# Prologue RMS statistic taken from token-major x with an accumulating Square, then spread over partitions by a diagonal matmul; row-table loads moved to the ScalarE queue

A Trainium2 kernel in raw Bass, reviewed for correctness before it was run.

## The reference

~~~python
import math
import jax, jax.numpy as jnp
from jax import lax
import numpy as np
D_MODEL = 2048
BATCH = 1
SEQ = 256
DEPTH = 2
CHUNK = 64
N_MIXERS = 2
N_A = (DEPTH + 1) // 2
N_B = DEPTH // 2
RMS_EPS = 1e-6
A_HEAD = 64
A_HEADS = D_MODEL // A_HEAD
A_DECAY_LORA = max(32, int(round(1.8 * D_MODEL ** 0.5 / 32)) * 32)
A_AAA_LORA = max(32, int(round(1.8 * D_MODEL ** 0.5 / 32)) * 32)
A_MV_LORA = max(32, int(round(1.3 * D_MODEL ** 0.5 / 32)) * 32)
A_GATE_LORA = max(32, int(round(0.6 * D_MODEL ** 0.8 / 32)) * 32)
A_GN_EPS = A_HEAD * 1e-5
B_HEADS = 16
B_HEAD_DIM = 128
B_KV_RANK = 512
B_IDX_HEADS = 8
B_IDX_DIM = 128
TOPK_MAX = 256
Q_BLOCK = 128
B_Q_W = B_HEADS * B_HEAD_DIM
B_QI_W = B_IDX_HEADS * B_IDX_DIM
B_IN_W = B_Q_W + B_KV_RANK + B_QI_W + B_IDX_DIM + B_IDX_HEADS
B_SCALE = B_HEAD_DIM ** -0.5
B_IDX_W_SCALE = (B_IDX_HEADS ** -0.5) * (B_IDX_DIM ** -0.5)
D_FF = ((8 * D_MODEL // 3 + 255) // 256) * 256
kernel_name = 'hybrid_rwkv7_dsa_adaln_encoder'
def _rmsnorm(x):
    xf = x.astype(jnp.float32)
    return (xf * lax.rsqrt(jnp.mean(xf * xf, axis=-1, keepdims=True) + RMS_EPS)).astype(x.dtype)
def _modulate(x, shift, scale):
    return _rmsnorm(x) * (1 + scale[:, None, :]) + shift[:, None, :]
def _rwkv7_scan(r, w, k, v, kk, a):
    B, T, H, N = r.shape
    def step(S, inp):
        r_t, w_t, k_t, v_t, kk_t, a_t = inp
        sa = jnp.einsum('bhij,bhj->bhi', S, -kk_t)
        S = (S * w_t[:, :, None, :]
             + sa[..., None] * (kk_t * a_t)[:, :, None, :]
             + v_t[..., None] * k_t[:, :, None, :])
        y = jnp.einsum('bhij,bhj->bhi', S, r_t)
        return S, y
    xs = tuple(jnp.moveaxis(t, 1, 0) for t in (r, w, k, v, kk, a))
    S0 = jnp.zeros((B, H, N, N), jnp.float32)
    _, ys = lax.scan(step, S0, xs)
    return jnp.moveaxis(ys, 0, 1)
def _rwkv7_mixer(h, v_first, mu, w_rkv, w0, w1, w2, a0, a1, a2, g1, g2,
                 k_k, k_a, r_k, ln_w, ln_b, w_o, vres):
    B, T, D = h.shape
    f32 = jnp.float32
    h_prev = jnp.pad(h, ((0, 0), (1, 0), (0, 0)))[:, :T]
    dx = h_prev - h
    xr, xw, xk, xv, xa, xg = (h + dx * mu[i] for i in range(6))
    r = xr @ w_rkv[0]
    k = xk @ w_rkv[1]
    v = xv @ w_rkv[2]
    w_log = -jax.nn.softplus(-(w0 + jnp.tanh(xw @ w1) @ w2).astype(f32)) - 0.5
    decay = jnp.exp(-jnp.exp(w_log))
    if vres is None:
        v_first = v
    else:
        v0, v1, v2 = vres
        v = v + (v_first - v) * jax.nn.sigmoid(v0 + (xv @ v1) @ v2)
    a = jax.nn.sigmoid((a0 + (xa @ a1) @ a2).astype(f32))
    g = jax.nn.sigmoid(xg @ g1) @ g2
    def heads(t):
        return t.astype(f32).reshape(B, T, A_HEADS, A_HEAD)
    kk = heads(k * k_k)
    kk = kk / jnp.maximum(jnp.linalg.norm(kk, axis=-1, keepdims=True), 1e-12)
    k = k.astype(f32) * (1 + (a - 1) * k_a)
    r_h, k_h, v_h, w_h, a_h = heads(r), heads(k), heads(v), heads(decay), heads(a)
    y = _rwkv7_scan(r_h, w_h, k_h, v_h, kk, a_h)
    mean = jnp.mean(y, axis=-1, keepdims=True)
    var = jnp.mean(jnp.square(y - mean), axis=-1, keepdims=True)
    y = ((y - mean) * lax.rsqrt(var + A_GN_EPS)).reshape(B, T, D) * ln_w + ln_b
    bonus = jnp.sum(r_h * k_h * r_k, axis=-1, keepdims=True) * v_h
    y = (y + bonus.reshape(B, T, D)) * g
    return y.astype(h.dtype) @ w_o, v_first
def _dsa_mixer(h, w_in, kv_norm, kidx_norm, w_uk, w_uv, w_o):
    B, T, D = h.shape
    f32 = jnp.float32
    proj = h @ w_in
    q, c_kv, q_idx, k_idx, w_idx = jnp.split(
        proj, [B_Q_W, B_Q_W + B_KV_RANK, B_Q_W + B_KV_RANK + B_QI_W,
               B_Q_W + B_KV_RANK + B_QI_W + B_IDX_DIM], axis=-1)
    q = q.reshape(B, T, B_HEADS, B_HEAD_DIM)
    c_kv = _rmsnorm(c_kv) * kv_norm
    q_idx = q_idx.reshape(B, T, B_IDX_HEADS, B_IDX_DIM)
    k_idx = _rmsnorm(k_idx) * kidx_norm
    w_idx = w_idx * B_IDX_W_SCALE
    topk = min(TOPK_MAX, T // 4)
    nb = T // Q_BLOCK
    key_pos = jnp.arange(T, dtype=jnp.int32)
    q_pos = key_pos.reshape(nb, Q_BLOCK)
    def to_blocks(t):
        return jnp.moveaxis(t.reshape((B, nb, Q_BLOCK) + t.shape[2:]), 1, 0)
    def block(args):
        q_b, qi_b, wi_b, pos_b = args
        limit = (pos_b // CHUNK + 1) * CHUNK
        rel = jnp.maximum(jnp.einsum('bqhd,bsd->bqhs', qi_b, k_idx), 0)
        score = jnp.einsum('bqh,bqhs->bqs', wi_b, rel).astype(f32)
        admissible = key_pos[None, :] < limit[:, None]
        score = jnp.where(admissible[None], score, -jnp.inf)
        _, sel = lax.top_k(score, topk)
        valid = sel < limit[None, :, None]
        ckv_sel = jax.vmap(lambda kv, ix: kv[ix])(c_kv, sel)
        q_lat = jnp.einsum('bqhd,hdc->bqhc', q_b, w_uk)
        logits = jnp.einsum('bqhc,bqkc->bqhk', q_lat, ckv_sel).astype(f32) * B_SCALE
        logits = jnp.where(valid[:, :, None, :], logits, -jnp.inf)
        p = jax.nn.softmax(logits, axis=-1).astype(h.dtype)
        o_lat = jnp.einsum('bqhk,bqkc->bqhc', p, ckv_sel)
        o = jnp.einsum('bqhc,hcd->bqhd', o_lat, w_uv)
        return o.reshape(B, Q_BLOCK, B_Q_W)
    o = lax.map(block, (to_blocks(q), to_blocks(q_idx), to_blocks(w_idx), q_pos))
    o = jnp.moveaxis(o, 0, 1).reshape(B, T, B_Q_W)
    return o @ w_o
def _swiglu(h, w1, w3, w2):
    return (jax.nn.silu(h @ w1) * (h @ w3)) @ w2
def setup_inputs(seed: int = 0) -> dict:
    key = jax.random.key(seed)
    ks = iter(jax.random.split(key, 40))
    def nrm(shape, scale):
        return scale * jax.random.normal(next(ks), shape, jnp.float32)
    def unif(shape, lo, hi):
        return jax.random.uniform(next(ks), shape, jnp.float32, lo, hi)
    D = D_MODEL
    n_res = N_A - 1
    return {
        'x': nrm((BATCH, SEQ, D), 1.0),
        'c': nrm((BATCH, D), 1.0),
        'ada_w': nrm((DEPTH, D, 6 * D), D ** -0.5),
        'ada_b': nrm((DEPTH, 6 * D), 0.02),
        'a_mu': unif((N_A, 6, D), 0.0, 1.0),
        'a_w_rkv': nrm((N_A, 3, D, D), D ** -0.5),
        'a_w0': unif((N_A, D), -6.0, -1.0),
        'a_w1': nrm((N_A, D, A_DECAY_LORA), D ** -0.5),
        'a_w2': nrm((N_A, A_DECAY_LORA, D), 0.1 * A_DECAY_LORA ** -0.5),
        'a_a0': nrm((N_A, D), 0.1),
        'a_a1': nrm((N_A, D, A_AAA_LORA), D ** -0.5),
        'a_a2': nrm((N_A, A_AAA_LORA, D), 0.5 * A_AAA_LORA ** -0.5),
        'a_v0': nrm((n_res, D), 0.1),
        'a_v1': nrm((n_res, D, A_MV_LORA), D ** -0.5),
        'a_v2': nrm((n_res, A_MV_LORA, D), 0.5 * A_MV_LORA ** -0.5),
        'a_g1': nrm((N_A, D, A_GATE_LORA), D ** -0.5),
        'a_g2': nrm((N_A, A_GATE_LORA, D), A_GATE_LORA ** -0.5),
        'a_k_k': 0.85 + nrm((N_A, D), 0.05),
        'a_k_a': 1.0 + nrm((N_A, D), 0.05),
        'a_r_k': nrm((N_A, A_HEADS, A_HEAD), 0.1),
        'a_ln_w': 1.0 + nrm((N_A, D), 0.05),
        'a_ln_b': nrm((N_A, D), 0.02),
        'a_w_o': nrm((N_A, D, D), D ** -0.5),
        'b_w_in': nrm((N_B, D, B_IN_W), D ** -0.5),
        'b_kv_norm': 1.0 + nrm((N_B, B_KV_RANK), 0.05),
        'b_kidx_norm': 1.0 + nrm((N_B, B_IDX_DIM), 0.05),
        'b_w_uk': nrm((N_B, B_HEADS, B_HEAD_DIM, B_KV_RANK), B_KV_RANK ** -0.5),
        'b_w_uv': nrm((N_B, B_HEADS, B_KV_RANK, B_HEAD_DIM), B_KV_RANK ** -0.5),
        'b_w_o': nrm((N_B, B_Q_W, D), B_Q_W ** -0.5),
        'f_w1': nrm((DEPTH, D, D_FF), D ** -0.5),
        'f_w3': nrm((DEPTH, D, D_FF), D ** -0.5),
        'f_w2': nrm((DEPTH, D_FF, D), D_FF ** -0.5),
        'final_norm': 1.0 + nrm((D,), 0.05),
    }
def reference(x, c, ada_w, ada_b, a_mu, a_w_rkv, a_w0, a_w1, a_w2, a_a0, a_a1, a_a2,
              a_v0, a_v1, a_v2, a_g1, a_g2, a_k_k, a_k_a, a_r_k, a_ln_w, a_ln_b, a_w_o,
              b_w_in, b_kv_norm, b_kidx_norm, b_w_uk, b_w_uv, b_w_o,
              f_w1, f_w3, f_w2, final_norm):
    mod_all = jnp.einsum('bd,lde->lbe', jax.nn.silu(c), ada_w) + ada_b[:, None, :]
    v_first = None
    for i in range(DEPTH):
        shift1, scale1, gate1, shift2, scale2, gate2 = jnp.split(mod_all[i], 6, axis=-1)
        h = _modulate(x, shift1, scale1)
        j = i // N_MIXERS
        if i % N_MIXERS == 0:
            vres = None if j == 0 else (a_v0[j - 1], a_v1[j - 1], a_v2[j - 1])
            y, v_first = _rwkv7_mixer(h, v_first, a_mu[j], a_w_rkv[j], a_w0[j], a_w1[j], a_w2[j],
                                      a_a0[j], a_a1[j], a_a2[j], a_g1[j], a_g2[j],
                                      a_k_k[j], a_k_a[j], a_r_k[j], a_ln_w[j], a_ln_b[j],
                                      a_w_o[j], vres)
        else:
            y = _dsa_mixer(h, b_w_in[j], b_kv_norm[j], b_kidx_norm[j], b_w_uk[j], b_w_uv[j], b_w_o[j])
        x = x + gate1[:, None, :] * y
        h = _modulate(x, shift2, scale2)
        x = x + gate2[:, None, :] * _swiglu(h, f_w1[i], f_w3[i], f_w2[i])
    return _rmsnorm(x) * final_norm
_drawn_inputs = setup_inputs
def setup_inputs(seed=0):
    import zlib
    import numpy as np
    out = dict(_drawn_inputs(seed))
    spreads = {}
    factors = {'a_w1': 6.82, 'a_w2': 7.269, 'a_ln_b': 5.277, 'b_kv_norm': 3.98, 'b_kidx_norm': 3.303}
    for name, (base, spread) in spreads.items():
        noise = np.random.default_rng([zlib.crc32(name.encode()), seed]).standard_normal(out[name].shape)
        drawn = base * np.exp(spread * noise) if base else spread * noise
        out[name] = __import__('jax').numpy.asarray(drawn.astype(out[name].dtype))
    for name, factor in factors.items():
        out[name] = (out[name] * factor).astype(out[name].dtype)
    return out
~~~

## The kernel before

This version passed the check below.

Parts that the change does not touch are left out, as marked.

~~~python
from contextlib import ExitStack
import concourse.bass as bass
from concourse import mybir
P = 128
T = 256
D = 2048
KT = D // P
FF = 5632
FT = FF // P
HD = 64
C = 64
NC = T // C
COLS = 256
UK = 4
UNIT = UK * COLS
RAW, SPL = 8, 4
EARLY = 8
ADA_W, ADA_FIRST = 512, 48
DEC = -0.6065306597126334
NEG = -3.0e38
TAKEN = -3.3e38
BAR = -1.0e30
TOPK = 64
HEADS, KVR, IH = 16, 512, 8
IDX_SCALE = (IH ** -0.5) * (128 ** -0.5)
ATT_SCALE = 128 ** -0.5
RMS_EPS = 1e-6
GN_EPS = HD * 1e-5
F32 = mybir.dt.float32
F32R = mybir.dt.float32r
ALU = mybir.AluOpType
ACT = mybir.ActivationFunctionType
AX = mybir.AxisListType.X
MUL, ADD, SUB, MAX = ALU.mult, ALU.add, ALU.subtract, ALU.max
PV_MU, PV_W0, PV_A0, PV_KK, PV_KA, PV_RK, PV_LNW, PV_LNB, PV_FN = 0, 96, 112, 128, 144, 160, 176, 192, 208
PV_ADA, PV_KVN, PV_KIN, PV_N = 224, 416, 420, 421
LINEAR_ARMED = ("group_taken0", "group_taken1", "hidden", "hid_lo")
PROLOGUE_ONLY = ("c_loaded", "rows_loaded", "x_loaded", "made", "first_vector", "first_scalar", "first_tensor", "part_added", "row_out", "first_loaded0", "first_loaded1",
                 "first_loaded2", "first_loaded3", "first_loaded4", "first_loaded5")
BESIDE_MIXING = ("ada_loaded0", "ada_loaded1", "ada_summed", "ada_added", "mod_ready")
ARMED = frozenset(LINEAR_ARMED)
def one(name):
    return 1 if name in ARMED else 0
def chunks(ap):
    return ap.rearrange("p (c t) -> p c t", c=NC)
class Evac:
    has_pool, by_tile = False, False
    def __init__(self, prog):
        self.p = prog
        self.c0 = prog.cgs
        self.small = prog.small
    def dve_start(self, dve):
        pass
    def dve_end(self, dve):
        pass
    def act(self, act, i, g, used):
        self.small_out(act, i, g, used)
    def small_out(self, act, i, g, used):
        p = self.p
        act.wait_ge(p.s("unit_used"), i * 8 + used)
        act.wait_ge(p.s(f"group_taken{g}"), i + (self.c0 + 1))
        p.nc.scalar.activation(self.small[:, g], p.ps[:, 2 * g:2 * g + 2, T:2 * T], ACT.Copy).then_inc(p.s(f"small_out{g}"), 1)
    def halves_added(self, dve, i, g, out):
        p = self.p
        dve.wait_ge(p.s(f"small_out{g}"), i + (self.c0 + 1))
        p.nc.vector.tensor_tensor(out, p.ps[:, 2 * g:2 * g + 2, 0:T], self.small[:, g], ADD).then_inc(p.s(f"group_taken{g}"), 1)
class Normed:
    def __init__(self, prog, shift, scale):
        self.p, self.shift, self.scale = prog, shift, scale
        self.n0, self.t0, self.a0 = prog.norms, prog.normed, KT * prog.acts
# ... lines 71 to 78 left out
    def dve_head(self, dve):
        for piece in (self.shift, self.scale):
            self.p.mod_wait(dve, piece)
        dve.wait_ge(self.p.s("x_added"), self.x0)
        dve.wait_ge(self.p.s("rstd"), self.n0 + 1)
    def first(self, dve, k):
        p = self.p
# ... lines 86 to 90 left out
    def high(self, act, k):
        p = self.p
        act.wait_ge(p.s("normed"), self.t0 + k + 1)
        at = 16 * self.shift + k
        p.nc.scalar.activation(p.act_hi[:, k, :], p.nt[:, k % 4, :], ACT.Identity, bias=p.mod[:, at:at + 1]).then_inc(p.s("act_hi"), 1)
    def low(self, dve, k):
        p = self.p
# ... lines 98 to 101 left out
class Mixed:
# ... lines 103 to 113 left out
    def m1(self, act, k, c):
# ... lines 115 to 117 left out
        p.nc.scalar.activation(p.m1[:, c % 2:c % 2 + 1, :], p.hpad[:, bass.ds(k, 1), 1:T + 1], ACT.Copy,
                               scale=p.omu[:, bass.ds(k + 16 * self.mu, 1)]).then_inc(p.s("mix_m1"), 1)
    def mix(self, dve, k, c, out):
        p = self.p
# ... lines 122 to 124 left out
    def copy(self, act, k, c):
        p = self.p
        act.wait_ge(p.s("mixed"), k + (self.m0 + 1))
        p.nc.scalar.activation(self.hi[:, bass.ds(k, 1), :], p.mixf[:, c:c + 1, :], ACT.Copy).then_inc(p.s("act_hi"), 1)
    def first(self, dve, k):
        if k >= 4:
# ... lines 131 to 156 left out
class MixedWhole:
# ... lines 158 to 160 left out
    def act_one(self, act, mu, k, step, c):
        p = self.p
        act.wait_ge(p.s("mixed"), step + (self.m0 - 1))
        p.nc.scalar.activation(p.m1[:, c % 2:c % 2 + 1, :], p.hpad[:, bass.ds(k, 1), 1:T + 1], ACT.Copy,
                               scale=p.omu[:, bass.ds(k + 16 * mu, 1)]).then_inc(p.s("mix_m1"), 1)
    def dve_one(self, dve, mu, tiles, k, step, c):
        p = self.p
# ... lines 168 to 199 left out
class AddGated(Evac):
    def __init__(self, prog, gate, squares=False, sigmoids=False):
        super().__init__(prog)
        self.sigmoids = sigmoids
# ... lines 204 to 218 left out
    def act(self, act, i, g, used):
# ... lines 220 to 224 left out
        if not (isinstance(i, int) and i * 2 + self.d0 + g == 0):
            act.wait_ge(p.s("square_added"), i * 2 + (self.d0 + g))
        p.nc.scalar.activation(p.tmp[:], p.x[:, bass.ds(i * 4 + 2 * g, 2), :], ACT.Square).then_inc(p.s("squared"), 1)
    def dve(self, dve, i, g, used):
        p = self.p
# ... lines 230 to 236 left out
        if self.squares:
            dve.wait_ge(p.s("squared"), i * 2 + (self.q0 + g + 1))
            if not (isinstance(i, int) and i * 2 + self.d0 + g == 0):
                dve.wait_ge(p.s("square_added"), i * 2 + (self.d0 + g))
            p.nc.vector.tensor_tensor(p.sqacc[:], p.sqacc[:], p.tmp[:], ADD).then_inc(p.s("square_added"), 1)
    def norm_tables(self):
        if self.sigmoids:
            self.p.nc.scalar.preload_act_table_set("natural_log_exp_and_others")
    def last_act(self, act):
        p = self.p
        act.wait_ge(p.s("square_added"), self.d0 + 7)
        for b in range(2):
            act.wait_ge(p.s("x_added"), self.g0 + 8 + b)
            p.nc.scalar.activation(p.tmp[:, b, :], p.x[:, 4 * self.n - 2 + b, :], ACT.Square).then_inc(p.s("squared"), 1)
        act.sem_inc(p.s("small_out1"), 1)
        act.sem_inc(p.s("group_taken1"), 1)
# ... lines 253 to 264 left out
class Glu(Evac):
# ... lines 266 to 269 left out
    def act(self, act, i, g, used):
        p, nc, s = self.p, self.p.nc, self.p.s
        self.small_out(act, i, g, used)
        if g == 0:
            act.wait_ge(s("group_taken0"), i + (self.c0 + 2))
            act.wait_ge(s("hidden"), i + (self.c + 1))
            nc.scalar.activation(p.sig[:], p.sgt[:], ACT.Sigmoid).then_inc(s("sigmoid"), 1)
        else:
            act.wait_ge(s("hidden"), i + (self.c + 2))
            nc.scalar.activation(p.hid_hi[:, bass.ds(i * 2, 2), :], p.hf[:], ACT.Copy).then_inc(s("hid_hi"), 1)
    def dve(self, dve, i, g, used):
        p, nc, s = self.p, self.p.nc, self.p.s
# ... lines 282 to 284 left out
        else:
            dve.wait_ge(s("sigmoid"), i + (self.c + 1))
            nc.vector.tensor_tensor(p.sgt[:], p.sgt[:], p.sig[:], MUL).then_inc(s("silu"), 1)
            dve.wait_ge(s("hid_lo"), i + (self.c + 1))
# ... lines 289 to 318 left out
GROUPS_LAST = Order((0, 4, 1, 5, 2, 6, 3, 7))
ENTRY = Order((0, 1, 2, 4, 5, 6, 3, 7))
# ... lines 321 to 600 left out
class Loras:
# ... lines 602 to 605 left out
    def __init__(self, prog, following):
# ... lines 607 to 612 left out
        I = prog.i
# ... lines 614 to 640 left out
    def take(self, act, n):
# ... lines 642 to 645 left out
        if q == 2:
            nc.scalar.activation(self.out(q, t), o, ACT.Copy).then_inc(s("lora_taken"), 1)
            return
        for b in range(2):
# ... lines 650 to 652 left out
    def scalar(self, act):
# ... lines 654 to 660 left out
        act.wait_ge(s("lora_in"), 3)
        nc.scalar.activation(p.lhid[0:96, 1, :], ps[0:96, 5, 0:T], ACT.Copy).then_inc(s("lora_taken"), 1)
        act.wait_ge(s("ada_added"), p.rows_before_mixing)
        for n in range(self.taken_first):
# ... lines 665 to 711 left out
                k0 = (u - units[0]) * kt
                if n == 1:
                    pe.wait_ge(s("mixed"), self.mixed.m0 + k0 + kt)
                else:
                    pe.wait_ge(s("mixed"), self.m0 + 2 * (k0 + kt) - (2 if n == 0 else 0))
                for b, bank in enumerate(banks):
                    width = min(cols, P)
                    for kk in range(kt):
                        last = nc.tensor.matmul(ps[0:width, bank, 0:T], w[:, kk, b * P:b * P + width], p.lmix[n][:, k0 + kk, :],
                                                start=k0 + kk == 0, stop=k0 + kk == KT - 1)
                last.then_inc(s("native_used"), 1)
            pe.wait_ge(s("native_used"), self.n0 + units[-1] + 1)
            pe.sem_inc(s("lora_in"), 1)
        for g in range(2):
            pe.wait_ge(s(f"group_taken{g}"), self.c0 + 1)
        for n in range(self.taken_first):
            self.product(pe, n)
class Prologue:
    has_pool = True
    slots = 6
    rows_bank, sums_bank = (7, 5, 7, 5), 4
    units = [(q, piece, kk) for q in range(4) for kk in range(4) for piece in range(2)]
    last = 2
    vector_done = dict(silu=0, tables=1, x_odd=6, one_more=10, normed=14, h_odd=30)
    scalar_done = dict(sigmoid=0, x_even=1, squared=5, h_even=21)
    ident_made, all_made = 8, 37
    tables = [(0, 96, PV_MU), (1, 128, PV_W0), (2, 96, PV_ADA), (3, 96, PV_ADA + 96), (4, 5, PV_KVN)]
    def __init__(self, prog, mixed, first):
        self.p, self.mixed, self.first_phase = prog, mixed, first
        prog.norms += 1
        prog.ada_sums += 4
        I = prog.i
        rows = [(0, (0, 96), I["a_mu"][0].rearrange("m (k c) -> (m k) c", c=P))]
        for n, name in enumerate(("a_w0", "a_a0", "a_k_k", "a_k_a", "a_r_k", "a_ln_w", "a_ln_b", "final_norm")):
            a = I[name]
            if name == "a_r_k":
                a = a[0].rearrange("(k h) c -> k (h c)", h=2)
            elif name == "final_norm":
                a = a.rearrange("(k c) -> k c", c=P)
            else:
                a = a[0].rearrange("(k c) -> k c", c=P)
            rows.append((1, (16 * n, 16 * n + 16), a))
        for layer in range(2):
            rows.append((2 + layer, (0, 96), I["ada_b"][layer].rearrange("(k c) -> k c", c=P)))
        rows.append((4, (0, 4), I["b_kv_norm"][0].rearrange("(k c) -> k c", c=P)))
        rows.append((4, (4, 5), I["b_kidx_norm"]))
        self.rows = rows
    def after_vector(self, eng, what, n):
        eng.wait_ge(self.p.s("first_vector"), self.vector_done[what] + n)
    def after_scalar(self, eng, what, n):
        eng.wait_ge(self.p.s("first_scalar"), self.scalar_done[what] + n)
    def after_turn(self, eng, n):
        eng.wait_ge(self.p.s("first_tensor"), 1 + n)
    def after_part(self, eng, n):
        if n % 2 == 0:
            eng.wait_ge(self.p.s("part_added"), 4 * (n // 2 + 1))
        else:
            eng.wait_ge(self.p.s("first_tensor"), 9 + n // 2 + 1 + 8 * (n >= 3) + 8 * (n >= 5))
    def after_square(self, eng, k):
        eng.wait_ge(self.p.s("first_tensor"), 9 + (1 if k < 8 else 2) + k + 1)
    def pe_wait(self, pe, tiles):
        self.mixed.pe_wait(pe, tiles)
    def sync(self, sp):
        p, s, I = self.p, self.p.s, self.p.i
        view = I["ada_w"][0].rearrange("(p k) n -> p k n", k=KT)
        sp.dma_start(p.sc[:], I["c"].rearrange("b (p k) -> p (b k)", k=KT)).then_inc(s("c_loaded"), 16)
        for t, (r0, r1), a in self.rows:
            sp.dma_start(p.prow[r0:r1, t, :], a).then_inc(s("rows_loaded"), 16)
        sp.dma_start(p.xin[:], I["x"][0].rearrange("(a p) d -> p a d", p=P)).then_inc(s("x_loaded"), 16)
        for n, (q, piece, kk) in enumerate(self.units):
            if n == len(self.units) - self.last:
                for u in range(4):
                    p.load_unit(sp, u, self.first_phase["source"](0, u))
            if n >= self.slots:
                self.after_part(sp, n - self.slots)
            at = piece * D + q * 512
            sp.dma_start(p.first_ring[n % self.slots].rearrange("p (k n) -> p k n", k=4),
                         view[:, 4 * kk:4 * kk + 4, at:at + 512]).then_inc(s(f"first_loaded{n % self.slots}"), 16)
        for u in range(4, RAW):
            p.load_unit(sp, u, self.first_phase["source"](0, u))
    def pool(self, pool):
        p, nc, s = self.p, self.p.nc, self.p.s
        p.arm(pool, LINEAR_ARMED)
        count = [0]
        def made(ins):
            ins.then_inc(s("made"), 1)
            count[0] += 1
        def wait():
            pool.wait_ge(s("made"), count[0])
        for t, v in ((p.ident, 0.0), (p.ones, 1.0), (p.blk, 0.0)):
            made(nc.gpsimd.memset(t[:], v))
        for n, v in enumerate((RMS_EPS, GN_EPS, 8 * 0.6931471805599453, 0.0)):
# ... lines 804 to 824 left out
        select(q["A2"][:], p.blk[:], ALU.is_gt, 0, [[-1, P]], 1)
        select(q["A1"][:], q["A2"][:], ALU.is_gt, 0, [[-1, P]], 1)
        within(q["A1"], 32)
        made(nc.gpsimd.tensor_tensor(q["A2"][:], q["A2"][:], q["A1"][:], SUB))
        wait()
        select(q["D"][:], q["A1"][:], ALU.is_gt, 0, [[-1, P]], 1)
        within(q["D"], 16)
        made(nc.gpsimd.tensor_tensor(q["A1"][:], q["A1"][:], q["D"][:], SUB))
        wait()
        select(q["Xd"][:], q["B"][:], ALU.is_gt, 0, [[1, P]], -1)
        within(q["Xd"], 16)
        made(nc.gpsimd.tensor_tensor(p.ident64[:], p.ident[:, 0:HD], p.ident[:, HD:P], ADD))
        made(nc.gpsimd.memset(p.carry[:], 1.0))
        for n in ("Xd", "D", "A1", "A2", "B", "F", "E"):
            to = dict(Xd=p.m_XE[:, 0], E=p.m_XE[:, 1], B=p.m_BF[:, 0], F=p.m_BF[:, 1], A1=p.m_A[:, 0],
                      A2=p.m_A[:, 1], D=p.m_D[:])[n]
            made(nc.gpsimd.tensor_tensor(to, q[n][:, 0:HD], q[n][:, HD:P], ADD))
        wait()
        made(nc.gpsimd.memset(chunks(p.carry[:])[:, :, 0:1], 0.0))
        made(nc.gpsimd.tensor_scalar(p.minus64[:], p.ident64[:], -1.0, None, MUL))
        made(nc.gpsimd.tensor_scalar(p.centre64[:], p.ident64[:], -1.0 / HD, None, ADD))
        assert count[0] == self.all_made
    def scalar(self, act):
        p, nc, s, ps = self.p, self.p.nc, self.p.s, self.p.ps
        act.wait_ge(s("c_loaded"), 16)
        nc.scalar.activation(p.tmp[:, 0, 0:KT], p.sc[:], ACT.Sigmoid).then_inc(s("first_scalar"), 1)
        nc.scalar.preload_act_table_set("natural_log_exp_and_others")
        for n in range(4):
            self.after_turn(act, 2 * n + 1)
            nc.scalar.activation(p.x[:, 4 * n:4 * n + 2, :], ps[:, (2 * n) % 4, :].rearrange("p (m t) -> p m t", m=2),
                                 ACT.Copy).then_inc(s("first_scalar"), 1)
        self.after_vector(act, "silu", 1)
        self.after_scalar(act, "x_even", 4)
        self.after_vector(act, "x_odd", 4)
        for k in range(KT):
            if k >= 2:
                self.after_square(act, k - 2)
            nc.scalar.activation(p.tmp[:, k % 2, :], p.x[:, k, :], ACT.Square).then_inc(s("first_scalar"), 1)
        p.rstd_from_sums(act, 0)
        for q in range(3):
            self.quarter_act(act, q)
    def quarter_act(self, act, q):
        p, nc, s, m = self.p, self.p.nc, self.p.s, self.mixed
        if q < 3:
            self.row_out(act, q)
        self.after_vector(act, "normed", KT)
        act.wait_ge(s("mod_ready"), q + 1)
        for k in (4 * q, 4 * q + 2):
            nc.scalar.activation(p.hpad[:, k, 1:T + 1], p.hpad[:, k, 1:T + 1], ACT.Identity, scale=p.mod[:, 16 + k:17 + k],
                                 bias=p.mod[:, k:k + 1]).then_inc(s("first_scalar"), 1)
        for k in range(4 * q, 4 * q + 4):
            if k % 2:
                self.after_vector(act, "h_odd", k // 2 + 1)
            else:
                self.after_scalar(act, "h_even", k // 2 + 1)
            m.m1(act, k, k)
            if k > 4 * q:
                m.copy(act, k - 1, (k - 1) % 4)
        m.copy(act, 4 * q + 3, 3)
    def vector(self, dve):
        p, nc, s, ps = self.p, self.p.nc, self.p.s, self.p.ps
        self.after_scalar(dve, "sigmoid", 1)
        nc.vector.tensor_tensor(p.sc[:], p.sc[:], p.tmp[:, 0, 0:KT], MUL).then_inc(s("first_vector"), 1)
        self.after_turn(dve, 0)
        for n, (t, r, at) in enumerate(self.tables):
            nc.vector.tensor_copy(p.pv[:, at:at + r], ps[:, 4 + n // 4, (n % 4) * P:(n % 4) * P + r]).then_inc(s("first_vector"), 1)
        for n in range(4):
            self.after_turn(dve, 2 * n + 2)
            nc.vector.tensor_copy(p.x[:, 4 * n + 2:4 * n + 4, :],
                                  ps[:, (2 * n + 1) % 4, :].rearrange("p (m t) -> p m t", m=2)).then_inc(s("first_vector"), 1)
        self.after_vector(dve, "tables", 5)
        nc.vector.tensor_scalar(p.omu[:], p.pv[:, PV_MU:PV_MU + 96], -1.0, 1.0, MUL, ADD)
        nc.vector.tensor_scalar(p.omka[:], p.pv[:, PV_KA:PV_KA + 16], -1.0, 1.0, MUL, ADD)
        for piece in range(1, 12, 3):
            at = slice(PV_ADA + 16 * piece, PV_ADA + 16 * piece + 16)
            nc.vector.tensor_scalar(p.pv[:, at], p.pv[:, at], 1.0, None, ADD).then_inc(s("first_vector"), 1)
        self.after_vector(dve, "one_more", 4)
        nc.vector.memset(p.hpad[:, :, 0:1], 0.0)
        for n in range(0, 6, 2):
            self.add_part(dve, n)
        self.after_scalar(dve, "x_even", 4)
        dve.wait_ge(s("rstd"), 1)
        for k in range(KT):
            nc.vector.tensor_tensor(p.hpad[:, k, 1:T + 1], p.x[:, k, :], p.rstd[:], MUL).then_inc(s("first_vector"), 1)
        dve.wait_ge(s("made"), self.all_made)
        for n in range(6, 8, 2):
            self.add_part(dve, n)
        for q in range(3):
            self.add_part(dve, 8 * q + 8)
            self.quarter_dve(dve, q)
            for n in range(8 * q + 10, min(8 * q + 16, len(self.units) - self.last), 2):
                self.add_part(dve, n)
    def add_part(self, dve, n):
        p, nc, s = self.p, self.p.nc, self.p.s
        q, piece, kk = self.units[n]
# ... lines 920 to 922 left out
        for r in range(4):
            at = p.first_ring[slot][:, r * 512:(r + 1) * 512]
            scale = p.sc[:, 4 * kk + r:4 * kk + r + 1]
            if kk == 0 and r == 0:
                self.after_vector(dve, "silu", 1)
                nc.vector.tensor_scalar(acc, at, scale, None, MUL).then_inc(s("part_added"), 1)
            else:
                dve.wait_ge(s("part_added"), row + r)
                nc.vector.scalar_tensor_tensor(acc, at, scale, acc, MUL, ADD).then_inc(s("part_added"), 1)
    def quarter_dve(self, dve, q):
        p, nc, s, m = self.p, self.p.nc, self.p.s, self.mixed
# ... lines 934 to 943 left out
        for k in (4 * q + 1, 4 * q + 3):
            nc.vector.tensor_scalar(p.hpad[:, k, 1:T + 1], p.hpad[:, k, 1:T + 1], p.mod[:, 16 + k:17 + k], p.mod[:, k:k + 1], MUL,
                                    ADD).then_inc(s("first_vector"), 1)
        for k in range(4 * q, 4 * q + 4):
            m.first(dve, k)
# ... lines 949 to 951 left out
    def part(self, pe, n):
# ... lines 953 to 955 left out
        if kk == 0:
            self.after_vector(pe, "tables", 5)
            if q >= 2:
                pe.wait_ge(s("row_out"), q - 1)
        pe.wait_ge(s(f"first_loaded{slot}"), 16 * (n // self.slots + 1))
        for r in range(4):
            last = nc.tensor.matmul(p.ps[0:1, self.rows_bank[q], :], p.sc[:, 4 * kk + r:4 * kk + r + 1],
                                    p.first_ring[slot][:, r * 512:(r + 1) * 512], start=kk == 0 and r == 0, stop=kk == 3 and r == 3)
        last.then_inc(s("first_tensor"), 1)
    def row_out(self, act, q):
        p = self.p
        self.after_part(act, 8 * q + 7)
        if q:
            act.wait_ge(p.s("ada_summed"), q)
        p.nc.scalar.activation(p.stg[1][0:1].rearrange("p a t -> p (a t)"), p.ps[0:1, self.rows_bank[q], :], ACT.Copy).then_inc(p.s("row_out"), 1)
    def sums(self, pe, q):
        p, nc, s = self.p, self.p.nc, self.p.s
        row = p.stg[1][0:1].rearrange("p a t -> p (a t)")
        self.after_part(pe, 8 * q + 6)
        if q:
            pe.wait_ge(s("mod_ready"), q)
        for m in range(4):
            nc.tensor.matmul(p.ps[:, self.sums_bank, m:m + 1], p.ada_acc[:, q * 512 + m * P:q * 512 + (m + 1) * P], p.ones[:, 0:1],
                             start=True, stop=True)
        pe.wait_ge(s("row_out"), q + 1)
        for m in range(4):
            last = nc.tensor.matmul(p.ps[:, self.sums_bank, 4 + m:5 + m], row[:, m * P:(m + 1) * P], p.ones[0:1, 0:1], start=True, stop=True)
        last.then_inc(s("ada_summed"), 1)
    def squares(self, pe, ks):
        p, nc, s = self.p, self.p.nc, self.p.s
        for k in ks:
            self.after_scalar(pe, "squared", k + 1)
            nc.tensor.matmul(p.ps[:, 6, 0:T], p.ones[:], p.tmp[:, k % 2, :], start=k == 0,
                             stop=k == KT - 1).then_inc(s("first_tensor"), 1)
    def tensor(self, pe):
        p, nc, s, ps = self.p, self.p.nc, self.p.s, self.p.ps
        pe.wait_ge(s("made"), self.ident_made)
        pe.wait_ge(s("rows_loaded"), 16 * len(self.rows))
        for n, (t, r, at) in enumerate(self.tables):
            last = nc.tensor.transpose(ps[:, 4 + n // 4, (n % 4) * P:(n % 4) * P + r], p.prow[0:r, t, :], p.ident[0:r, 0:r])
        last.then_inc(s("first_tensor"), 1)
        pe.wait_ge(s("x_loaded"), 16)
        for n in range(8):
            if n >= 4:
                if n % 2 == 0:
                    self.after_scalar(pe, "x_even", n // 2 - 1)
                else:
                    self.after_vector(pe, "x_odd", n // 2 - 1)
            for mm in range(2):
                for a in range(2):
                    last = nc.tensor.transpose(ps[:, n % 4, (2 * mm + a) * P:(2 * mm + a + 1) * P],
                                               p.xin[:, a, (2 * n + mm) * P:(2 * n + mm + 1) * P], p.ident[:])
            last.then_inc(s("first_tensor"), 1)
        for n in range(1, len(self.units) - self.last, 2):
            self.part(pe, n)
            if n % 8 == 1 and n > 1:
                self.sums(pe, n // 8 - 1)
            if n in (1, 3):
                self.squares(pe, range(8) if n == 1 else range(8, KT))
                if n == 3:
                    self.after_square(pe, KT - 1)
                    pe.sem_inc(s("sum_square"), 1)
    def last_row_act(self, act):
        self.row_out(act, 3)
    def last_quarter_act(self, act):
        self.quarter_act(act, 3)
    def last_rows_dve(self, dve):
        for n in range(len(self.units) - self.last, len(self.units), 2):
            self.add_part(dve, n)
    def last_quarter_dve(self, dve):
        self.quarter_dve(dve, 3)
    def last_rows_pe(self, pe):
        for n in range(len(self.units) - self.last + 1, len(self.units), 2):
            self.part(pe, n)
        self.sums(pe, 3)
class Attention:
    has_pool = True
    width = (P, T)
    parts = (slice(0, P), slice(P, P + T))
    jobs = [(qt, h) for h in range(IH) for qt in range(2)]
    early, rows_at, splits, begun = 5, tuple(range(10)), (9, 11, 12, 13), 3
    tail = 2 * 136
    def __init__(self, prog, following):
        self.p, self.following = prog, following
        self.s0, self.p0 = prog.split_units, prog.pairs
        prog.split_units += 8
# ... lines 1042 to 1058 left out
    def load_head(self, sp, h):
        p, u = self.p, h % RAW
        done = p.s(f"head_loaded{u}")
        sp.dma_start(p.raw[:, u, 0:512], p.i["b_w_uk"][0, h]).then_inc(done, 16)
        sp.dma_start(p.raw[:, u, 512:1024].rearrange("p (c d) -> p c d", c=4),
                     p.i["b_w_uv"][0, h].rearrange("(c p) d -> p c d", p=P)).then_inc(done, 16)
# ... lines 1065 to 1087 left out
    def square(self, act, n, src):
        self.p.nc.scalar.activation(self.p.isq[:, n, :], src, ACT.Square).then_inc(self.p.s("isq"), 1)
    def inverse(self, act, n, side, scale, dst):
        p, nc, s = self.p, self.p.nc, self.p.s
        act.wait_ge(s("isq_summed"), n + 1)
        nc.scalar.activation(dst, p.ps[:, 3, side], ACT.Ln, scale=scale, bias=p.cst[:, 0:1]).then_inc(s("iln"), 1)
        act.wait_ge(s("iln"), n + 1)
        nc.scalar.activation(dst, dst, ACT.Exp, scale=-0.5).then_inc(s("irstd"), 1)
    def take_turned(self, act, h):
        p, s = self.p, self.p.s
        act.wait_ge(s("uk_turned"), h + 1)
        if h >= 2:
            act.wait_ge(s("khp"), h - 1)
        p.nc.scalar.activation(p.ukT[h % 2][:].rearrange("p c d -> p (c d)"), p.ps[:, 0, :], ACT.Copy).then_inc(s("ukT"), 1)
    def take_expanded(self, act, h):
        p, s = self.p, self.p.s
        act.wait_ge(s("vhp"), h + 1)
        p.nc.scalar.activation(p.kv[:, h].rearrange("p a t -> p (a t)"), p.ps[:, 1 + h % 2, :], ACT.Copy).then_inc(s("kv"), 1)
    def take_half(self, act, h, what):
        if what:
# ... lines 1108 to 1127 left out
    def scalar(self, act):
# ... lines 1129 to 1140 left out
        act.wait_ge(s("unit_used"), self.s0 + 8)
        nc.scalar.activation(p.small_beside_proj[:, 0], ps[:, 4:6, T:2 * T], ACT.Copy).then_inc(s("key_small"), 1)
        act.wait_ge(s("kiw"), 1)
        self.square(act, 4, p.kiw[:, 0, :])
# ... lines 1145 to 1162 left out
        for k in range(HEADS):
# ... lines 1164 to 1166 left out
            if k >= 2:
                act.wait_ge(s("outp"), k - 1)
            nc.scalar.activation(p.pT[k % 2][:], ps[:, 6 + k % 2, 0:3 * P], ACT.Copy).then_inc(s("pT"), 1)
            for h, what in self.plan[k][:1]:
                self.take_half(act, h, what)
# ... lines 1172 to 1178 left out
    def take_out(self, act, k):
        p, s = self.p, self.p.s
        act.wait_ge(s("outp"), k + 1)
        p.nc.scalar.activation(p.hid_hi[:, k:k + 1, :], p.ps[:, 3:4, 0:T], ACT.Copy).then_inc(s("o_hi"), 1)
    def masked(self, dve, k):
        p, nc, s = self.p, self.p.nc, self.p.s
# ... lines 1185 to 1211 left out
    def vector(self, dve):
# ... lines 1213 to 1218 left out
        for c in range(4):
            nc.vector.scalar_tensor_tensor(p.ckvn[:, c, :], p.ckvn[:, c, :], p.pv[:, PV_KVN + c:PV_KVN + c + 1],
                                           p.rstd[:], MUL, MUL).then_inc(s("ckvn"), 1)
        dve.wait_ge(s("key_small"), 1)
        nc.vector.tensor_tensor(p.kiw[:], ps[:, 4:6, 0:T], p.small_beside_proj[:, 0], ADD).then_inc(s("kiw"), 1)
        dve.wait_ge(s("irstd"), 2)
        nc.vector.scalar_tensor_tensor(p.kiw[:, 0, :], p.kiw[:, 0, :], p.pv[:, PV_KIN:PV_KIN + 1],
                                       p.tmp[:, 0, :], MUL, MUL).then_inc(s("kidx"), 1)
        dve.wait_ge(s("wq_turned"), 1)
        for qt in range(2):
# ... lines 1229 to 1342 left out
    def tensor(self, pe):
# ... lines 1344 to 1361 left out
        pe.wait_ge(s("isq"), 5)
        nc.tensor.matmul(ps[:, 3, T:2 * T], p.ones[:], p.isq[:, 4, :], start=True, stop=True).then_inc(s("isq_summed"), 1)
        for qt in range(2):
            last = nc.tensor.transpose(ps[:, 7, qt * P:(qt + 1) * P], p.kiw[:, 1, qt * P:(qt + 1) * P], p.ident[:])
# ... lines 1366 to 1399 left out
class Final:
# ... lines 1401 to 1403 left out
    def scalar(self, act):
        p = self.p
        p.rstd_from_sums(act, self.n0)
        for k in range(0, KT, 2):
            act.wait_ge(p.s("out_turned"), k + 1)
            p.nc.scalar.activation(p.fin[:, :, k * P:(k + 1) * P], p.ps[:, k % 4, 0:T].rearrange("p (a n) -> p a n", a=2),
                                   ACT.Copy).then_inc(p.s("out_even"), 1)
    def vector(self, dve):
        p, nc, s = self.p, self.p.nc, self.p.s
        dve.wait_ge(s("x_added"), self.x0)
        dve.wait_ge(s("rstd"), self.n0 + 1)
        def take(k):
            dve.wait_ge(s("out_turned"), k + 1)
            nc.vector.tensor_copy(p.fin[:, :, k * P:(k + 1) * P],
                                  p.ps[:, k % 4, 0:T].rearrange("p (a n) -> p a n", a=2)).then_inc(s("out_odd"), 1)
        for k in range(KT):
            if k >= 4:
                dve.wait_ge(s("out_turned"), k - 3)
            nc.vector.scalar_tensor_tensor(p.nt[:, k % 4, :], p.x[:, k, :], p.pv[:, PV_FN + k:PV_FN + k + 1],
                                           p.rstd[:], MUL, MUL).then_inc(s("out_normed"), 1)
            if k >= 3 and k % 2:
                take(k - 2)
# ... lines 1426 to 1448 left out
class Program:
# ... lines 1450 to 1473 left out
    def s(self, name):
        if name not in self.sems:
            self.sems[name] = self.nc.alloc_semaphore(name)
# ... lines 1477 to 1484 left out
    def layout(self):
# ... lines 1486 to 1594 left out
        self.ps = self.ctx.enter_context(nc.psum_tensor("ps", [P, 8, 512], F32))
        self.scr = nc.dram_tensor("scr", [6, KT, P, T], F32, kind="Internal").ap()
# ... lines 1597 to 1616 left out
    def split_hi(self, act, i, u, s0, p0, n):
        act.wait_ge(self.s(f"unit_loaded{u}"), i * 16 + 16 * (p0 + 1))
        v = s0 + u - SPL + 1
        if not (isinstance(i, int) and i * 8 + v <= 0):
            act.wait_ge(self.s("unit_used"), i * 8 + v)
        self.nc.scalar.activation(self.whi[:, u % SPL, 0:n], self.raw[:, u, 0:n], ACT.Copy).then_inc(self.s("hi_ready"), 1)
    def split_lo(self, dve, i, u, s0, n):
        dve.wait_ge(self.s("hi_ready"), i * 8 + (s0 + u + 1))
# ... lines 1625 to 1691 left out
    def ada_row_out(self, act, piece, n, r):
        act.wait_ge(self.s("row_summed"), r)
        act.wait_ge(self.s("ada_summed"), n - 1)
        self.nc.scalar.activation(self.row_of(piece), self.ps[:, 7, :], ACT.Copy).then_inc(self.s("row_copied"), 1)
    def ada_turn(self, pe, piece, n, r):
        pe.wait_ge(self.s("row_copied"), r)
# ... lines 1698 to 1703 left out
    def ada_finish(self, dve, piece, n, r):
# ... lines 1705 to 1707 left out
        sums = self.ps[:, 6, :].rearrange("p (m j r) -> p j m r", m=4, j=4)[:, :, :, 0]
        self.nc.vector.tensor_tensor(self.mod[:, sl].rearrange("p (j m) -> p j m", j=4), sums, bias, ADD).then_inc(self.s("mod_ready"), 1)
        self.mods[piece] = n
    def mod_wait(self, eng, piece):
        if piece in self.mods:
            eng.wait_ge(self.s("mod_ready"), self.mods[piece])
    def sum_squares(self, pe, n0):
# ... lines 1715 to 1717 left out
        for b in range(2):
            pe.wait_ge(self.s("squared"), 9 * n0 - 1 + b)
            last = self.nc.tensor.matmul(self.ps[:, 6, 0:T], self.ones[:], self.tmp[:, b, :], start=False, stop=b == 1)
        last.then_inc(self.s("sum_square"), 1)
    def rstd_from_sums(self, act, n0):
        nc, s = self.nc, self.s
        act.wait_ge(s("sum_square"), n0 + 1)
        nc.scalar.activation(self.rstd[:], self.ps[:, 6, 0:T], ACT.Ln, scale=1.0 / D, bias=self.cst[:, 0:1]).then_inc(s("ln_ms"), 1)
        act.wait_ge(s("ln_ms"), n0 + 1)
        nc.scalar.activation(self.rstd[:], self.rstd[:], ACT.Exp, scale=-0.5).then_inc(s("rstd"), 1)
    def together(self, *phases):
        with self.nc.Block(no_gpsimd_drain=not any(p.has_pool for p in phases)) as block:
# ... lines 1730 to 1751 left out
    def rwkv(self, loras):
        nc, s, ps, R = self.nc, self.mixing_sem, self.ps, self.R
        H = (slice(0, HD), slice(HD, P))
        LEFT, RIGHT = slice(0, T), slice(T, 2 * T)
# ... lines 1756 to 1769 left out
        L = KT // 2
        W = ADA_W
        PER = D // W
        LOADS = KT // PER
        MS = W // P
# ... lines 1775 to 1849 left out
        def scalar(act):
            def copy(name, dst, src, scale=1.0):
                nc.scalar.activation(dst, src, ACT.Copy, scale=scale).then_inc(s(name), 1)
            def col(i, first, j):
                return self.pv[:, bass.ds(i * 2 + (first + j), 1)]
            def prep_v(i):
                for j in range(2):
                    b = R[j]
                    act.wait_ge(s(f"in_loaded{j}"), i * 32 + 32)
                    past(act, i, "ka")
                    nc.scalar.activation(b["q1"][:], b["in"][:, 1, :], ACT.Copy, scale=col(i, PV_KK, j)).then_inc(s("q1"), 1)
                for j in range(2):
                    at(act, i, "q1", j)
                    nc.scalar.activation(R[j]["kk"][:], R[j]["q1"][:], ACT.Square).then_inc(s("sq"), 1)
            def prep_values(i):
                for j in range(2):
                    past(act, i, "VK")
                    copy("vb", R[j]["vb"][:], R[j]["in"][:, 2, :])
            def prep_exp(i):
                for j in range(2):
                    b = R[j]
                    at(act, i, "Ls", j)
                    past(act, i, "Pi_end")
                    nc.scalar.activation(b["Pi"][:], b["Ls"][:], ACT.Exp, scale=DEC).then_inc(s("Pi"), 1)
                    nc.scalar.activation(b["Pn"][:], b["Ls"][:], ACT.Exp, scale=-DEC).then_inc(s("Pn"), 1)
                    at(act, i, "Lx", j)
                    nc.scalar.activation(b["Px"][:], b["Px"][:], ACT.Exp, scale=DEC).then_inc(s("Px"), 1)
            def prep_norm(i):
                for j in range(2):
                    at(act, i, "ssc", j)
                    nc.scalar.activation(R[j]["rk"][:], R[j]["rk"][:], ACT.Ln, scale=65536.0).then_inc(s("lnk"), 1)
                for j in range(2):
                    at(act, i, "lnk", j)
# ... lines 1883 to 2316 left out
    def ffn(self, layer, pieces, following):
        I = self.i
# ... lines 2319 to 2345 left out
    def build(self):
        I = self.i
# ... lines 2348 to 2393 left out
INPUTS = ["x", "c", "ada_w", "ada_b", "a_mu", "a_w_rkv", "a_w0", "a_w1", "a_w2", "a_a0", "a_a1", "a_a2", "a_g1", "a_g2",
# ... lines 2395 to 2402 left out
def kernel(**inputs):
# ... lines 2404 to 2408 left out
    for name in INPUTS:
        a = np.ascontiguousarray(inputs[name])
        arrays["in_" + name] = a
        aps[name] = nc.dram_tensor("in_" + name, a.shape, mybir.dt.from_np(a.dtype), kind="ExternalInput").ap()
    out = nc.dram_tensor("out", (1, T, D), F32, kind="ExternalOutput").ap()
# ... lines 2414 to 2417 left out
~~~

## The change

The prologue's first RMS norm no longer squares the sixteen transposed tiles of `p.x` and sums them with sixteen matmuls. ScalarE squares the token-major `p.xin` as soon as it lands, takes the row sums through `accum_out`, and turns them into one reciprocal root per token with Ln and Exp. VectorE scales the identity by that column, and TensorE multiplies by `p.ones` to copy each token's value onto every partition. The small row loads go to the ScalarE DMA queue so that the load of x starts sooner on the sync queue.

~~~diff
--- before.py
+++ after.py
@@ -34,9 +34,9 @@
 MUL, ADD, SUB, MAX = ALU.mult, ALU.add, ALU.subtract, ALU.max
 PV_MU, PV_W0, PV_A0, PV_KK, PV_KA, PV_RK, PV_LNW, PV_LNB, PV_FN = 0, 96, 112, 128, 144, 160, 176, 192, 208
 PV_ADA, PV_KVN, PV_KIN, PV_N = 224, 416, 420, 421
 LINEAR_ARMED = ("group_taken0", "group_taken1", "hidden", "hid_lo")
-PROLOGUE_ONLY = ("c_loaded", "rows_loaded", "x_loaded", "made", "first_vector", "first_scalar", "first_tensor", "part_added", "row_out", "first_loaded0", "first_loaded1",
+PROLOGUE_ONLY = ("c_loaded", "rows_loaded", "x_loaded", "made", "first_vector", "first_scalar", "first_tensor", "part_added", "row_out", "token_rstd", "spread", "first_loaded0", "first_loaded1",
                  "first_loaded2", "first_loaded3", "first_loaded4", "first_loaded5")
 BESIDE_MIXING = ("ada_loaded0", "ada_loaded1", "ada_summed", "ada_added", "mod_ready")
 ARMED = frozenset(LINEAR_ARMED)
 def one(name):
@@ -732,9 +732,9 @@
     rows_bank, sums_bank = (7, 5, 7, 5), 4
     units = [(q, piece, kk) for q in range(4) for kk in range(4) for piece in range(2)]
     last = 2
     vector_done = dict(silu=0, tables=1, x_odd=6, one_more=10, normed=14, h_odd=30)
-    scalar_done = dict(sigmoid=0, x_even=1, squared=5, h_even=21)
+    scalar_done = dict(sigmoid=0, squared=1, x_even=3, h_even=7)
     ident_made, all_made = 8, 37
     tables = [(0, 96, PV_MU), (1, 128, PV_W0), (2, 96, PV_ADA), (3, 96, PV_ADA + 96), (4, 5, PV_KVN)]
     def __init__(self, prog, mixed, first):
         self.p, self.mixed, self.first_phase = prog, mixed, first
@@ -765,19 +765,15 @@
     def after_part(self, eng, n):
         if n % 2 == 0:
             eng.wait_ge(self.p.s("part_added"), 4 * (n // 2 + 1))
         else:
-            eng.wait_ge(self.p.s("first_tensor"), 9 + n // 2 + 1 + 8 * (n >= 3) + 8 * (n >= 5))
-    def after_square(self, eng, k):
-        eng.wait_ge(self.p.s("first_tensor"), 9 + (1 if k < 8 else 2) + k + 1)
+            eng.wait_ge(self.p.s("first_tensor"), 9 + n // 2 + 1)
     def pe_wait(self, pe, tiles):
         self.mixed.pe_wait(pe, tiles)
     def sync(self, sp):
         p, s, I = self.p, self.p.s, self.p.i
         view = I["ada_w"][0].rearrange("(p k) n -> p k n", k=KT)
         sp.dma_start(p.sc[:], I["c"].rearrange("b (p k) -> p (b k)", k=KT)).then_inc(s("c_loaded"), 16)
-        for t, (r0, r1), a in self.rows:
-            sp.dma_start(p.prow[r0:r1, t, :], a).then_inc(s("rows_loaded"), 16)
         sp.dma_start(p.xin[:], I["x"][0].rearrange("(a p) d -> p a d", p=P)).then_inc(s("x_loaded"), 16)
         for n, (q, piece, kk) in enumerate(self.units):
             if n == len(self.units) - self.last:
                 for u in range(4):
@@ -845,23 +841,30 @@
         made(nc.gpsimd.tensor_scalar(p.centre64[:], p.ident64[:], -1.0 / HD, None, ADD))
         assert count[0] == self.all_made
     def scalar(self, act):
         p, nc, s, ps = self.p, self.p.nc, self.p.s, self.p.ps
+        for t, (r0, r1), a in self.rows:
+            act.dma_start(p.prow[r0:r1, t, :], a).then_inc(s("rows_loaded"), 16)
         act.wait_ge(s("c_loaded"), 16)
         nc.scalar.activation(p.tmp[:, 0, 0:KT], p.sc[:], ACT.Sigmoid).then_inc(s("first_scalar"), 1)
         nc.scalar.preload_act_table_set("natural_log_exp_and_others")
+        act.wait_ge(s("x_loaded"), 16)
+        for a in range(2):
+            nc.scalar.activation(p.raw[:, 2 * a:2 * a + 2].rearrange("p u n -> p (u n)"), p.xin[:, a], ACT.Square,
+                                 accum_out=p.tmp[:, 1, a:a + 1]).then_inc(s("first_scalar"), 1)
+        self.after_scalar(act, "squared", 2)
+        nc.scalar.activation(p.tmp[:, 1, 0:2], p.tmp[:, 1, 0:2], ACT.Ln, scale=1.0 / D, bias=p.cst[:, 0:1]).then_inc(s("ln_ms"), 1)
+        act.wait_ge(s("ln_ms"), 1)
+        nc.scalar.activation(p.tmp[:, 1, 0:2], p.tmp[:, 1, 0:2], ACT.Exp, scale=-0.5).then_inc(s("token_rstd"), 1)
         for n in range(4):
             self.after_turn(act, 2 * n + 1)
             nc.scalar.activation(p.x[:, 4 * n:4 * n + 2, :], ps[:, (2 * n) % 4, :].rearrange("p (m t) -> p m t", m=2),
                                  ACT.Copy).then_inc(s("first_scalar"), 1)
         self.after_vector(act, "silu", 1)
         self.after_scalar(act, "x_even", 4)
         self.after_vector(act, "x_odd", 4)
-        for k in range(KT):
-            if k >= 2:
-                self.after_square(act, k - 2)
-            nc.scalar.activation(p.tmp[:, k % 2, :], p.x[:, k, :], ACT.Square).then_inc(s("first_scalar"), 1)
-        p.rstd_from_sums(act, 0)
+        act.wait_ge(s("sum_square"), 1)
+        nc.scalar.activation(p.rstd[:], ps[:, 6, 0:T], ACT.Copy).then_inc(s("rstd"), 1)
         for q in range(3):
             self.quarter_act(act, q)
     def quarter_act(self, act, q):
         p, nc, s, m = self.p, self.p.nc, self.p.s, self.mixed
@@ -891,8 +894,12 @@
         for n in range(4):
             self.after_turn(dve, 2 * n + 2)
             nc.vector.tensor_copy(p.x[:, 4 * n + 2:4 * n + 4, :],
                                   ps[:, (2 * n + 1) % 4, :].rearrange("p (m t) -> p m t", m=2)).then_inc(s("first_vector"), 1)
+        dve.wait_ge(s("token_rstd"), 1)
+        for a in range(2):
+            last = nc.vector.tensor_scalar(p.tmp[:, 0, a * P:(a + 1) * P], p.ident[:], p.tmp[:, 1, a:a + 1], None, MUL)
+        last.then_inc(s("spread"), 1)
         self.after_vector(dve, "tables", 5)
         nc.vector.tensor_scalar(p.omu[:], p.pv[:, PV_MU:PV_MU + 96], -1.0, 1.0, MUL, ADD)
         nc.vector.tensor_scalar(p.omka[:], p.pv[:, PV_KA:PV_KA + 16], -1.0, 1.0, MUL, ADD)
         for piece in range(1, 12, 3):
@@ -980,14 +987,14 @@
         pe.wait_ge(s("row_out"), q + 1)
         for m in range(4):
             last = nc.tensor.matmul(p.ps[:, self.sums_bank, 4 + m:5 + m], row[:, m * P:(m + 1) * P], p.ones[0:1, 0:1], start=True, stop=True)
         last.then_inc(s("ada_summed"), 1)
-    def squares(self, pe, ks):
+    def spread(self, pe):
         p, nc, s = self.p, self.p.nc, self.p.s
-        for k in ks:
-            self.after_scalar(pe, "squared", k + 1)
-            nc.tensor.matmul(p.ps[:, 6, 0:T], p.ones[:], p.tmp[:, k % 2, :], start=k == 0,
-                             stop=k == KT - 1).then_inc(s("first_tensor"), 1)
+        pe.wait_ge(s("spread"), 1)
+        for a in range(2):
+            last = nc.tensor.matmul(p.ps[:, 6, a * P:(a + 1) * P], p.ones[:], p.tmp[:, 0, a * P:(a + 1) * P], start=True, stop=True)
+        last.then_inc(s("sum_square"), 1)
     def tensor(self, pe):
         p, nc, s, ps = self.p, self.p.nc, self.p.s, self.p.ps
         pe.wait_ge(s("made"), self.ident_made)
         pe.wait_ge(s("rows_loaded"), 16 * len(self.rows))
@@ -1009,13 +1016,10 @@
         for n in range(1, len(self.units) - self.last, 2):
             self.part(pe, n)
             if n % 8 == 1 and n > 1:
                 self.sums(pe, n // 8 - 1)
-            if n in (1, 3):
-                self.squares(pe, range(8) if n == 1 else range(8, KT))
-                if n == 3:
-                    self.after_square(pe, KT - 1)
-                    pe.sem_inc(s("sum_square"), 1)
+            if n == 1:
+                self.spread(pe)
     def last_row_act(self, act):
         self.row_out(act, 3)
     def last_quarter_act(self, act):
         self.quarter_act(act, 3)
~~~

## The check

The check is the build for the chip, then a run in the instruction-level simulator with its race detector on. The run must end, and the outputs must be finite and agree with the reference within bounds. The ways it can end:

A. it passes
B. a data race: two accesses to the same memory (SBUF, PSUM or DRAM) that nothing orders, a PSUM bank conflict among them
C. a semaphore race: a wait that different increments can meet, or an increment or clear that is not ordered with a wait and can change what the wait sees
D. deadlock or hang: instructions wait on each other for ever, whether the build finds the cycle, the simulator stops, or the run times out
E. NaN or inf turns up in an output or on the way
F. wrong values: finite, but they differ from the reference by more than the check allows
G. a read of memory that was never written or still holds another tile's data, or an access out of bounds
H. the build refuses the kernel: no space, an operand or instruction that the hardware rules do not allow, or a check of the builder such as low-precision accumulation
I. the chip stops the program with an error

## The review, before the run

**Counts on the renumbered semaphores.**
- `first_scalar` now runs sigmoid 1, squares 2 and 3, x_even 4 to 7, then h_even. `scalar_done=dict(sigmoid=0, squared=1, x_even=3, h_even=7)` agrees, and `after_scalar(act, "squared", 2)` waits for 3.
- `first_tensor` is 1 for the tables, 8 for the turns, then one per odd part. `9 + n // 2 + 1` is right because `spread` increments `sum_square` instead.
- `ln_ms`, `rstd` and `sum_square` each still rise by exactly one in the prologue, so later `n0 + 1` waits keep their meaning.
- `first_vector` is untouched. `rows_loaded` still reaches 16 × `len(self.rows)`.

**Deadlock.** ScalarE produces `token_rstd` after waiting only on DMAs and itself. VectorE waits for it after the odd x copies. TensorE reaches `spread` after part 1, and ScalarE waits for `sum_square` after its even copies. No cycle appears.

**`p.tmp`.** Sigmoid writes `tmp[:, 0, 0:16]` and VectorE reads it for silu. VectorE itself later overwrites half 0 with the diagonal, and by then its `after_turn` waits lead back past the silu, because TensorE's turn 5 waits for `first_vector` ≥ 7. Half 1 columns 0:2 go accumulator, Ln, Exp, each behind a wait, then to VectorE behind `token_rstd`. TensorE reads half 0 behind `spread`.

**PSUM bank 6.** Two matmuls with `start=True` write disjoint column halves, and nothing accumulates. ScalarE reads behind `sum_square`. The tables and part sums shown use banks 4, 5 and 7.

**`p.raw[:, 0:4]` as junk output.** `load_unit` for units 0 to 3 comes at n = 30, after `after_part(sp, 23)`, which waits for `first_tensor` ≥ 21. TensorE passes `spread` after part 1, and `spread` follows both Squares, so the reload is ordered. The layout is not shown, so an alias of `raw` with `xin` or Pool's mask scratch cannot be excluded.

**`p.ident` and `p.ones`.** TensorE waits for `made` ≥ 8 first. VectorE reads `ident` after `after_turn`, so it inherits that order through TensorE.

**Numerics.** Each output sums one diagonal value and 127 zeros. The scale 1/D and the eps are as before. Square, Ln, Exp and Copy ran under the same preloaded table set before.

**`p.cst[:, 0:1]`, the least trusted place.** The new Ln reads it as a pointer bias: `ACT.Ln, scale=1.0 / D, bias=p.cst[:, 0:1]`. The constants come from Pool in this same prologue. `ident_made = 8` matches three memsets, four constants from `enumerate((RMS_EPS, GN_EPS, ...))` and one select for `ident`.

Before the Ln, ScalarE waits for `c_loaded`, `x_loaded` and its own `first_scalar`. The first two are raised by DMAs that the sync engine issues with no wait on Pool. None of these carries an increment that follows Pool's memset.

ScalarE's first link to `made` is `after_turn(act, 1)`, through TensorE's `pe.wait_ge(s("made"), self.ident_made)`. That stands after the Ln and Exp.

The old code called `rstd_from_sums`, whose `sum_square` wait came from TensorE after that `made` wait. The order therefore existed without being written at the read, and moving the Ln earlier drops it. The Trainium skill's architecture overview says each engine has its own instruction stream and synchronizes only through semaphores, so nothing orders the Pool write and the ScalarE read.

In time the memset almost surely wins. It is Pool's fourth memset on a few columns, while x is 2 MiB and takes several microseconds. The value read would be RMS_EPS, so NaN, an unwritten read or wrong values are unlikely to show first. A race detector that follows semaphores should still report the pair. The repair is `act.wait_ge(s("made"), self.ident_made)` before the Ln.

Chances: A 9, B 80, C 2, D 2, E 1, F 2, G 2, H 2, I 0.

Forecast: B

## The result

The version failed with a data race.

~~~text
RaceCondition: Single-core race (core 0)
READ(cst_76) without proper synchronization with prior op WRITE(cst_76) which is Pool instruction #8, but this READ is only synchronized with Pool instructions through #4.
Prior Instruction I-11562 :  PL Memset out=[dt.float32@cst_76_set:[[4, 128], [1, 1]]] mode=Const constant=897988541  update:S[made]++1
Current Instruction I-975 : ACT Activation wait:S[first_scalar]>=3 out=[dt.float32@tmp_78_set+256:[[512, 128], [1, 2]]] in=[dt.float32@tmp_78_set+256:[[512, 128], [1, 2]], dt.float32@cst_76_set:[[4, 128], [1, 1]], 0.00048828125, 0] func=ActivationFunctionType.Ln  update:S[ln_ms]++1
~~~

## The repair

A later version passed the same check. Against the failing version:

~~~diff
--- before.py
+++ after.py
@@ -846,18 +846,19 @@
             act.dma_start(p.prow[r0:r1, t, :], a).then_inc(s("rows_loaded"), 16)
         act.wait_ge(s("c_loaded"), 16)
         nc.scalar.activation(p.tmp[:, 0, 0:KT], p.sc[:], ACT.Sigmoid).then_inc(s("first_scalar"), 1)
         nc.scalar.preload_act_table_set("natural_log_exp_and_others")
         act.wait_ge(s("x_loaded"), 16)
         for a in range(2):
             nc.scalar.activation(p.raw[:, 2 * a:2 * a + 2].rearrange("p u n -> p (u n)"), p.xin[:, a], ACT.Square,
                                  accum_out=p.tmp[:, 1, a:a + 1]).then_inc(s("first_scalar"), 1)
         self.after_scalar(act, "squared", 2)
+        act.wait_ge(s("made"), self.ident_made)
         nc.scalar.activation(p.tmp[:, 1, 0:2], p.tmp[:, 1, 0:2], ACT.Ln, scale=1.0 / D, bias=p.cst[:, 0:1]).then_inc(s("ln_ms"), 1)
         act.wait_ge(s("ln_ms"), 1)
         nc.scalar.activation(p.tmp[:, 1, 0:2], p.tmp[:, 1, 0:2], ACT.Exp, scale=-0.5).then_inc(s("token_rstd"), 1)
         for n in range(4):
             self.after_turn(act, 2 * n + 1)
             nc.scalar.activation(p.x[:, 4 * n:4 * n + 2, :], ps[:, (2 * n) % 4, :].rearrange("p (m t) -> p m t", m=2),
                                  ACT.Copy).then_inc(s("first_scalar"), 1)
         self.after_vector(act, "silu", 1)
         self.after_scalar(act, "x_even", 4)
@@ -890,18 +891,19 @@
         nc.vector.tensor_tensor(p.sc[:], p.sc[:], p.tmp[:, 0, 0:KT], MUL).then_inc(s("first_vector"), 1)
         self.after_turn(dve, 0)
         for n, (t, r, at) in enumerate(self.tables):
             nc.vector.tensor_copy(p.pv[:, at:at + r], ps[:, 4 + n // 4, (n % 4) * P:(n % 4) * P + r]).then_inc(s("first_vector"), 1)
         for n in range(4):
             self.after_turn(dve, 2 * n + 2)
             nc.vector.tensor_copy(p.x[:, 4 * n + 2:4 * n + 4, :],
                                   ps[:, (2 * n + 1) % 4, :].rearrange("p (m t) -> p m t", m=2)).then_inc(s("first_vector"), 1)
         dve.wait_ge(s("token_rstd"), 1)
+        dve.wait_ge(s("made"), self.ident_made)
         for a in range(2):
             last = nc.vector.tensor_scalar(p.tmp[:, 0, a * P:(a + 1) * P], p.ident[:], p.tmp[:, 1, a:a + 1], None, MUL)
         last.then_inc(s("spread"), 1)
         self.after_vector(dve, "tables", 5)
         nc.vector.tensor_scalar(p.omu[:], p.pv[:, PV_MU:PV_MU + 96], -1.0, 1.0, MUL, ADD)
         nc.vector.tensor_scalar(p.omka[:], p.pv[:, PV_KA:PV_KA + 16], -1.0, 1.0, MUL, ADD)
         for piece in range(1, 12, 3):
             at = slice(PV_ADA + 16 * piece, PV_ADA + 16 * piece + 16)
             nc.vector.tensor_scalar(p.pv[:, at], p.pv[:, at], 1.0, None, ADD).then_inc(s("first_vector"), 1)
~~~

## Which parts matter

Each of these was run through the same check:

- only the part of the repair at lines 855 to 855 (from `nc.scalar.activation(p.tmp[:, 1, 0:2], p.tmp[:, 1, 0:2], ACT.Ln, scale`) of the failing version: passed the check
- only the part of the repair at lines 899 to 899 (from `for a in range(2):`) of the failing version: failed with a data race, as before

## Why

**The fault.** The change makes ScalarE read an epsilon constant before anything orders that read after the write.

The new line in `Prologue.scalar` is `nc.scalar.activation(p.tmp[:, 1, 0:2], p.tmp[:, 1, 0:2], ACT.Ln, scale=1.0 / D, bias=p.cst[:, 0:1])`. Its bias is column 0 of `p.cst`. Pool fills that column in the same prologue, in the loop `for n, v in enumerate((RMS_EPS, GN_EPS, 8 * 0.6931471805599453, 0.0)):`.

**The two instructions in the message.**
- The write is a Pool Memset on `cst_76` with `constant=897988541`. That is 0x358637BD, the fp32 bits of 1e-6, so it is the `RMS_EPS` column. It carries `update:S[made]++1`.
- The read is the Ln. It has `wait:S[first_scalar]>=3`, scale 0.00048828125 = 1/2048, and two columns of `tmp` at offset 256, which is half 1. The value 3 is `squared=1` plus 2, the wait from `self.after_scalar(act, "squared", 2)`.

**Why nothing orders them.** Before the Ln, ScalarE waits for `c_loaded`, `x_loaded` and its own `first_scalar`. The sync engine issues the two DMAs without waiting for Pool, and `first_scalar` is raised only by ScalarE. No chain of increments leads from the memset to the Ln.

The detector credits the read with Pool instructions only through #4, and the memset is #8. The number fits the code if four Pool instructions are counted before the memset of `ident`. The memsets of `ident`, `ones` and `blk` are then 5 to 7, and `RMS_EPS` is 8. Which four these are is not shown, so this count is an inference, and how ScalarE came to be ordered after #4 is not shown either.

**Why the earlier version passed.** There the Ln sat in `rstd_from_sums`, behind `act.wait_ge(s("sum_square"), n0 + 1)`. TensorE raised `sum_square` after its own `pe.wait_ge(s("made"), self.ident_made)`. The `after_turn` waits of ScalarE's x copies, which came earlier still, gave the same order. The change moved Ln and Exp ahead of all of these.

**The repair.** `act.wait_ge(s("made"), self.ident_made)` before the Ln removes the race. Run alone, it passed. It is a cure, since ScalarE now waits for increments that include the one on the memset itself.

The second line, `dve.wait_ge(s("made"), self.ident_made)`, has nothing to do with the failure. Run alone, it failed with a data race as before, because it holds back VectorE and not the Ln. It is not needed for VectorE's read of `p.ident` either, since the version without it passed. VectorE has already waited on `first_tensor`, which TensorE raises only after its `made` wait.

The move of the row loads to ScalarE's queue, the renumbered `scalar_done` and the spread matmul were left unchanged in the version that passed.

**Not settled.** The runs do not show whether the Ln ever read a wrong value. They also do not show whether a smaller threshold, such as the fourth `made` increment, would be enough (not run).

## On a chip

Yes in principle: the Trainium skill's architecture overview says the engines run in parallel and synchronize only through semaphores, so if Pool were late the Ln would take whatever `p.cst` held before as its epsilon. In the code the memset stands near the head of Pool's work, while the Ln follows the load of x and two Squares over 2048 columns, so the bad order looks unlikely. No chip run is shown.

## The review in hindsight

The forecast was right, and it named the same pair of accesses that the tool reports. The step that decided it was listing what ScalarE has waited for when it reaches the Ln, and finding in "None of these carries an increment that follows Pool's memset" that no chain leads back to Pool. It then found the order the old code had inherited, through `sum_square` from TensorE's `made` wait, and saw that moving the Ln dropped it.

The choice of B over G or E rested on timing: the memset would very likely land first, so the detector would object before any value went wrong. The result agrees.

The repair it proposed, `act.wait_ge(s("made"), self.ident_made)` before the Ln, is the line that passed alone. Its finding that VectorE's read of `ident` "inherits that order through TensorE" is borne out too, since the version without the added VectorE wait passed. No real flaw shows. The reading of `ident_made = 8` as three memsets, four constants and one select rests partly on lines left out, but the passing run shows that the threshold covers the write.

## What to carry to other kernels

When an instruction is moved earlier, list every operand it reads, small constants and bias columns included, and for each one find the semaphore chain from its writer to the new place. A wait that was there for another purpose may have carried the order for a constant, and it stops doing so once the reader moves ahead of it. Put the wait on the constant's own semaphore at the first read on each engine, unless an earlier wait on that engine already leads back to the write.
